# A change to a kernel

A Trainium2 kernel in Tile for eight cores. Each change is traced through the code before it is run; then its result is given, and at the end why.

## The reference

~~~python
import jax, jax.numpy as jnp
from jax import lax
import numpy as np
D_MODEL = 1024
BATCH = 1
SEQ = 1024
DEPTH = 2
N_A_LAYERS = DEPTH // 2
N_B_LAYERS = DEPTH - N_A_LAYERS
CHUNK = 128
GMLP_WIDTH = 2 * D_MODEL
GMLP_GROUPS = 8
N_HEADS = 16
HEAD_DIM = D_MODEL // N_HEADS
D_FF = 4 * D_MODEL
Q_BLOCK = 128
MOD_INIT = 0.5
EPS = 1e-6
kernel_name = "yoco_gmlp_stickbreaking_hybrid"
def _rmsnorm(x, g):
    xf = x.astype(jnp.float32)
    y = xf * lax.rsqrt(jnp.mean(xf * xf, axis=-1, keepdims=True) + EPS)
    return (y * g.astype(jnp.float32)).astype(x.dtype)
def _modulate(h, shift, scale):
    return h * (1 + scale[:, None, :]) + shift[:, None, :]
def _gmlp_mixer(h, w_in, v_norm_g, w_s, b_s, w_out):
    B, S, _ = h.shape
    uv = jax.nn.gelu(h @ w_in, approximate=False)
    u, v = jnp.split(uv, 2, axis=-1)
    v = _rmsnorm(v, v_norm_g)
    n_chunks = S // CHUNK
    v = v.reshape(B, n_chunks, CHUNK, GMLP_GROUPS, GMLP_WIDTH // GMLP_GROUPS)
    w_causal = jnp.tril(w_s)
    z = jnp.einsum("gts,bnsgc->bntgc", w_causal, v) + b_s.T[None, None, :, :, None]
    z = z.reshape(B, S, GMLP_WIDTH)
    return (u * z) @ w_out
def _stick_breaking(q, k, v):
    S = q.shape[2]
    scale = HEAD_DIM ** -0.5
    outs = []
    for blk in range(S // Q_BLOCK):
        t0 = blk * Q_BLOCK
        n_keys = t0 + Q_BLOCK
        qb = q[:, :, t0:n_keys]
        kb = k[:, :, :n_keys]
        vb = v[:, :, :n_keys]
        z = jnp.einsum("bhtd,bhsd->bhts", qb, kb,
                       preferred_element_type=jnp.float32) * scale
        t_pos = t0 + jnp.arange(Q_BLOCK)[:, None]
        s_pos = jnp.arange(n_keys)[None, :]
        causal = s_pos < t_pos
        log_beta = jax.nn.log_sigmoid(z)
        log_keep = jnp.where(causal, jax.nn.log_sigmoid(-z), 0.0)
        between = lax.cumsum(log_keep, axis=3, reverse=True) - log_keep
        weights = jnp.where(causal, jnp.exp(log_beta + between), 0.0)
        outs.append(jnp.einsum("bhts,bhsd->bhtd", weights.astype(vb.dtype), vb))
    return jnp.concatenate(outs, axis=2)
def setup_float32(seed: int = 0) -> dict:
    key = jax.random.key(0)
    ks = jax.random.split(key, 20)
    D = D_MODEL
    W = GMLP_WIDTH
    def nrm(k, shape, s):
        return jax.random.normal(k, shape, jnp.float32) * s
    return {
        "x": nrm(ks[0], (BATCH, SEQ, D), 1.0),
        "c": nrm(ks[1], (BATCH, D), 1.0),
        "mod_w": nrm(ks[2], (DEPTH, D, 6 * D), MOD_INIT * D ** -0.5),
        "mod_b": nrm(ks[3], (DEPTH, 6 * D), 0.02),
        "norm_g": 1.0 + nrm(ks[4], (DEPTH, 2, D), 0.02),
        "mlp_w_up": nrm(ks[5], (DEPTH, D, D_FF), D ** -0.5),
        "mlp_w_down": nrm(ks[6], (DEPTH, D_FF, D), D_FF ** -0.5),
        "a_w_in": nrm(ks[7], (N_A_LAYERS, D, 2 * W), D ** -0.5),
        "a_v_norm_g": 1.0 + nrm(ks[8], (N_A_LAYERS, W), 0.02),
        "a_w_spatial": nrm(ks[9], (N_A_LAYERS, GMLP_GROUPS, CHUNK, CHUNK), CHUNK ** -0.5),
        "a_b_spatial": 1.0 + nrm(ks[10], (N_A_LAYERS, GMLP_GROUPS, CHUNK), 0.02),
        "a_w_out": nrm(ks[11], (N_A_LAYERS, W, D), W ** -0.5),
        "kv_mod_w": nrm(ks[12], (D, 2 * D), MOD_INIT * D ** -0.5),
        "kv_mod_b": nrm(ks[13], (2 * D,), 0.02),
        "kv_norm_g": 1.0 + nrm(ks[14], (D,), 0.02),
        "kv_w": nrm(ks[15], (D, 2 * D), D ** -0.5),
        "k_norm_g": 1.0 + nrm(ks[16], (HEAD_DIM,), 0.02),
        "b_w_q": nrm(ks[17], (N_B_LAYERS, D, D), D ** -0.5),
        "q_norm_g": 1.0 + nrm(ks[18], (N_B_LAYERS, HEAD_DIM), 0.02),
        "b_w_out": nrm(ks[19], (N_B_LAYERS, D, D), D ** -0.5),
    }
def reference_float32(x, c, mod_w, mod_b, norm_g, mlp_w_up, mlp_w_down, a_w_in, a_v_norm_g,
              a_w_spatial, a_b_spatial, a_w_out, kv_mod_w, kv_mod_b, kv_norm_g, kv_w,
              k_norm_g, b_w_q, q_norm_g, b_w_out):
    B, S, D = x.shape
    k_shared = None
    v_shared = None
    for layer in range(DEPTH):
        mod = c @ mod_w[layer] + mod_b[layer]
        sh1, sc1, g1, sh2, sc2, g2 = jnp.split(mod, 6, axis=-1)
        h = _modulate(_rmsnorm(x, norm_g[layer, 0]), sh1, sc1)
        if layer < N_A_LAYERS:
            i = layer
            y = _gmlp_mixer(h, a_w_in[i], a_v_norm_g[i], a_w_spatial[i],
                            a_b_spatial[i], a_w_out[i])
        else:
            j = layer - N_A_LAYERS
            q = (h @ b_w_q[j]).reshape(B, S, N_HEADS, HEAD_DIM)
            q = _rmsnorm(q, q_norm_g[j]).transpose(0, 2, 1, 3)
            o = _stick_breaking(q, k_shared, v_shared)
            y = o.transpose(0, 2, 1, 3).reshape(B, S, D) @ b_w_out[j]
        x = x + g1[:, None, :] * y
        h = _modulate(_rmsnorm(x, norm_g[layer, 1]), sh2, sc2)
        y = jnp.square(jax.nn.relu(h @ mlp_w_up[layer])) @ mlp_w_down[layer]
        x = x + g2[:, None, :] * y
        if layer == N_A_LAYERS - 1:
            kv_shift, kv_scale = jnp.split(c @ kv_mod_w + kv_mod_b, 2, axis=-1)
            hk = _modulate(_rmsnorm(x, kv_norm_g), kv_shift, kv_scale)
            k_all, v_all = jnp.split(hk @ kv_w, 2, axis=-1)
            k_shared = _rmsnorm(k_all.reshape(B, S, N_HEADS, HEAD_DIM),
                                k_norm_g).transpose(0, 2, 1, 3)
            v_shared = v_all.reshape(B, S, N_HEADS, HEAD_DIM).transpose(0, 2, 1, 3)
    return x
_drawn_inputs = setup_float32
def setup_float32(seed=0):
    import zlib
    import numpy as np
    out = dict(_drawn_inputs(seed))
    spreads = {}
    factors = {'norm_g': 2.775,
     'a_v_norm_g': 8.0,
     'a_b_spatial': 7.583,
     'kv_mod_b': 6.496,
     'kv_norm_g': 8.0,
     'k_norm_g': 8.0,
     'q_norm_g': 8.0}
    for name, (base, spread) in spreads.items():
        noise = np.random.default_rng([zlib.crc32(name.encode()), seed]).standard_normal(out[name].shape)
        drawn = base * np.exp(spread * noise) if base else spread * noise
        out[name] = __import__('jax').numpy.asarray(drawn.astype(out[name].dtype))
    for name, factor in factors.items():
        out[name] = (out[name] * factor).astype(out[name].dtype)
    return out
def setup_inputs():
    return {k: jnp.asarray(v).astype(jnp.bfloat16) for k, v in setup_float32(0).items()}
def reference(**inputs):
    out = reference_float32(**{k: v.astype(jnp.float32) for k, v in inputs.items()})
    return jax.tree.map(lambda v: v.astype(jnp.bfloat16), out)
~~~

## The kernel

This version passes the check below.

~~~python
from contextlib import ExitStack
import concourse.bass as bass
from concourse import mybir
from concourse.masks import make_identity
ACT = mybir.ActivationFunctionType
ALU = mybir.AluOpType
ENG = mybir.EngineType
BF = mybir.dt.bfloat16
F16 = mybir.dt.float16
F32 = mybir.dt.float32
G = [list(range(8))]
EPS = 1e-6
ALL8 = ("core_a", "core_b", "hbm")
def input_shard_spec():
    return {
        "mlp_w_up": (None, None, ALL8),
        "mlp_w_down": (None, ALL8, None),
        "a_w_spatial": (None, ALL8, None, None),
        "a_b_spatial": (None, ALL8, None),
        "a_v_norm_g": (None, ALL8),
        "a_w_out": (None, ALL8, None),
        "b_w_q": (None, None, ALL8),
        "b_w_out": (None, ALL8, None),
    }
def kernel(tc, ins, outs):
    nc = tc.nc
    out = outs[0]
    pid = nc.sync.partition_id()
    with ExitStack() as es:
        const = es.enter_context(tc.sbuf_pool(name="const", bufs=1))
        wp = es.enter_context(tc.sbuf_pool(name="wp", bufs=1))
        act = es.enter_context(tc.sbuf_pool(name="act", bufs=2))
        mwp_stack = ExitStack()
        mwp = mwp_stack.enter_context(tc.sbuf_pool(name="mwp", bufs=1))
        pp = es.enter_context(tc.psum_pool(name="pp", bufs=4))
        pa = es.enter_context(tc.psum_pool(name="pa", bufs=2))
        def dep(inst, on, sync):
            kind = mybir.DependencyClass.Sync if sync else mybir.DependencyClass.NoSync
            tc.add_manual_dep(inst.ins, on.ins.name,
                              mybir.DependencyInfo(kind, mybir.DependencyReason.DATA), reason="order")
        def rows128(ap):
            return ap.rearrange("(k p) -> k p", p=128)
        def kp(ap):
            return ap.rearrange("(k p) c -> p k c", p=128)
        mw, modb = {}, {}
        def load_mod(i, src, bsrc, n, off, gate=None, pool=mwp, tag=None):
            mw[i] = pool.tile([128, 8, 128 * n], BF, name=f"mw{i}", tag=tag or f"mw{i}")
            modb[i] = const.tile([8, 128], BF, name=f"modb{i}")
            d = nc.sync.dma_start(out=mw[i][:], in_=kp(src)[:, :, bass.ds(pid * (128 * n) + off, 128 * n)])
            if gate is not None:
                dep(d, gate, True)
            nc.sync.dma_start(out=modb[i][0:n, :], in_=rows128(bsrc[bass.ds(pid * (128 * n) + off, 128 * n)]))
        cvec = const.tile([8, 128], BF, name="cvec")
        vec = const.tile([34, 128], BF, name="vec")
        vec2 = const.tile([32, 128], BF, name="vec2")
        xrow = act.tile([128, 4, 1024], BF, name="xrow", tag="hk", bufs=1)
        xr = const.tile([128, 1024], BF, name="xr")
        w_in = wp.tile([128, 8, 512], BF, name="w_in")
        w_in_d = kp(ins["a_w_in"][0, :, :])
        ws = const.tile([128, 128], BF, name="ws")
        bsp = const.tile([128, 128], BF, name="bsp")
        def load_x(eng, n):
            eng.dma_start(out=xrow[:, 2 * n:2 * n + 2, :],
                          in_=ins["x"][0, 256 * n:256 * n + 256, :].rearrange("(n p) d -> p n d", p=128))
        nc.scalar.dma_start(out=cvec[:], in_=rows128(ins["c"][0, :]))
        load_x(nc.scalar, 0)
        nc.scalar.dma_start(out=vec[32:34, :], in_=rows128(ins["a_v_norm_g"][0, :]))
        nc.scalar.dma_start(out=vec[0:32, :], in_=rows128(ins["norm_g"][:, :, :].flatten()))
        nc.vector.memset(vec2[:], 0.0)
        up, dn = {}, {}
        wqkv = wo = None
        for l in range(1):
            up[l] = wp.tile([128, 8, 512], BF, name=f"up{l}")
            dn[l] = wp.tile([128, 4, 1024], BF, name=f"dn{l}")
        w_out = wp.tile([128, 2, 1024], BF, name="w_out")
        def load_up(l, gate):
            if l == 1:
                up[l] = wp.tile([128, 8, 512], BF, name=f"up{l}")
            dep(nc.sync.dma_start(out=up[l][:], in_=kp(ins["mlp_w_up"][l, :, :])), gate, True)
        def load_dn(l, gate):
            if l == 1:
                dn[l] = wp.tile([128, 4, 1024], BF, name=f"dn{l}")
            dep(nc.sync.dma_start(out=dn[l][:], in_=kp(ins["mlp_w_down"][l, :, :])), gate, True)
        def load_qkv(gate):
            nonlocal wqkv, wo
            t = wp.tile([128, 4096], BF, name="wqkvo", tag="w_in")
            w = wqkv = t[:, 0:3072].rearrange("p (k c) -> p k c", k=8)
            wo = t[:, 3072:4096]
            dep(nc.sync.dma_start(out=w[:, :, 256:384], in_=kp(ins["b_w_q"][0, :, :])), gate, True)
            kvd = kp(ins["kv_w"][:, :])
            for s in range(2):
                nc.sync.dma_start(out=w[:, :, 128 * s:128 * s + 128],
                                  in_=kvd[:, :, bass.ds(pid * 128 + 1024 * s, 128)])
            nc.sync.dma_start(out=wo, in_=ins["b_w_out"][0, :, :])
        ident = const.tile([128, 128], BF, name="ident")
        make_identity(nc, ident[:])
        ident16 = const.tile([128, 128], F16, name="ident16")
        onesD = const.tile([128, 128], BF, name="onesD")
        nc.vector.memset(onesD[:], 1.0 / 1024)
        bones = const.tile([128, 128], BF, name="bones")
        nc.vector.memset(bones[:], 0.0)
        for e in range(2):
            nc.vector.memset(bones[64 * e:64 * e + 64, 64 * e:64 * e + 64], 1.0 / 64)
        def mask(name, dt, op, fill, base, cm):
            t = const.tile([128, 128], dt, name=name)
            nc.gpsimd.memset(t[:], 0.0 if fill else 1.0)
            nc.gpsimd.affine_select(out=t[:], in_=t[:], compare_op=op, fill=fill, base=base,
                                    pattern=[[-cm, 128]], channel_multiplier=cm)
            return t
        tri = mask("tri", BF, ALU.is_ge, 0.0, 0, 1)
        tric = mask("tric", BF, ALU.is_gt, 0.0, 0, -1)
        keepb = mask("keepb", BF, ALU.is_gt, 0.0, 0, -1)
        keep = mask("keep", F16, ALU.is_gt, 0.0, 0, -1)
        nc.gpsimd.tensor_copy(ident16[:], ident[:])
        epsb = const.tile([128, 1], F32, name="epsb")
        nc.vector.memset(epsb[:], EPS)
        mhalf = const.tile([128, 4], F32, name="mhalf")
        nc.gpsimd.memset(mhalf[:], -0.5)
        def ps_mm(dtype=F32, shape=(128, 512)):
            return pp.tile(list(shape), dtype, name="mm")
        def ps_az(dtype=F32, shape=(128, 512)):
            return pa.tile(list(shape), dtype, name="az", bufs=3)
        chain = [None]
        def exchange(dst, src, stream, **word):
            reducing = "reduce" in word
            with tc.collective(replica_groups=G, shared_outs=[dst], shared_ins=[src] if reducing else [],
                               sems=1, stream=stream) as cc:
                inc = cc.remote_dma_broadcast_einops(dst, src, remote_sem=cc.sems[0], **word)
                cc.wait_inc(cc.sems[0], inc, acquire=[dst], acquire_for_writing=[src] if reducing else [])
            if chain[0] is not None:
                dep(cc.last_trigger, chain[0], False)
                if reducing:
                    for ready in cc.barrier_signals:
                        tc.add_manual_dep(ready, chain[0].ins.name,
                                          mybir.DependencyInfo(mybir.DependencyClass.NoSync,
                                                               mybir.DependencyReason.DATA), reason="order")
            chain[0] = cc.last_trigger
            return cc.last_trigger
        def allgather(dst, src, stream):
            return exchange(dst, src, stream, repeat="R p f -> S p R f")
        def rscatter(dst, src, stream):
            return exchange(dst, src, stream, reduce="R p (S a) f -> S p (a f)", op=ALU.add, sizes={"S": 8})
        def alltoall(dst, src, stream):
            return exchange(dst, src, stream, rearrange="R p S f -> S p R f")
        gemv_last = [None, None]
        def gemv(*groups):
            tot = sum(n for _, n in groups)
            i0 = groups[0][0]
            ps = ps_az(F32, (128, 8))
            o = 0
            for i, n in groups:
                for b in range(n):
                    for k in range(8):
                        nc.tensor.matmul(ps[:, o + b:o + b + 1], mw[i][:, k, 128 * b:128 * b + 128], cT[:, k:k + 1],
                                         start=(k == 0), stop=False)
                    nc.tensor.matmul(ps[:, o + b:o + b + 1], modb[i][0:n, :], ident[0:n, b:b + 1],
                                     start=False, stop=True)
                o += n
            return gather_vectors(ps, groups, tot, i0)
        def gather_vectors(ps, groups, tot, i0):
            mine = const.tile([128, tot], F32, name=f"mm_{i0}")
            gemv_last[0] = nc.vector.tensor_copy(mine[:], ps[:, 0:tot])
            every = const.tile([128, 8, tot], F32, name=f"me_{i0}")
            gemv_last[1] = allgather(every[:], mine[:], "s")
            def vectors():
                res, o = [], 0
                for i, n in groups:
                    if len(groups) == 1:
                        flat = every[:].rearrange("p r b -> p (r b)")
                    else:
                        t = const.tile([128, 8, n], F32, name=f"mv_{i}")
                        nc.vector.tensor_copy(t[:], every[:, :, o:o + n])
                        flat = t[:].rearrange("p r b -> p (r b)")
                    res += [flat[:, 8 * v:8 * v + 8] for v in range(n)]
                    o += n
                return res
            return vectors
        c32 = const.tile([128, 8, 32], BF, name="c32")
        nc.vector.memset(c32[:], 0.0)
        sel = const.tile([128, 1], BF, name="sel")
        nc.vector.memset(sel[:], 0.0)
        for j in range(4):
            nc.vector.memset(sel[32 * j:32 * j + 1, :], 1.0)
        def gemv_rows(*groups):
            hls = []
            for i, n in groups:
                ps = ps_az()
                for kk in range(2):
                    for j in range(4):
                        nc.tensor.matmul(ps[32 * j:32 * j + 32, 0:128 * n], c32[:, 4 * kk + j, :], mw[i][:, 4 * kk + j, :],
                                         start=(kk == 0), stop=(kk == 1), skip_group_check=True)
                hl = act.tile([128, 2, 512], BF, name="mhl", tag="relu")
                nc.scalar.copy(hl[:, 0, 0:128 * n], ps[:, 0:128 * n])
                nc.vector.tensor_tensor(hl[:, 1, 0:128 * n], ps[:, 0:128 * n], hl[:, 0, 0:128 * n], ALU.subtract)
                hls.append(hl)
            def columns():
                tot = sum(n for _, n in groups)
                i0 = groups[0][0]
                ps = ps_az(F32, (128, 8))
                o = 0
                for (i, n), hl in zip(groups, hls):
                    for b in range(n):
                        for m in range(2):
                            nc.tensor.matmul(ps[:, o + b:o + b + 1], hl[:, m, 128 * b:128 * b + 128], sel[:],
                                             start=(m == 0), stop=False)
                        nc.tensor.matmul(ps[:, o + b:o + b + 1], modb[i][0:n, :], ident[0:n, b:b + 1],
                                         start=False, stop=True)
                    o += n
                return gather_vectors(ps, groups, tot, i0)
            return columns
        def scaled(dst_name, sc, g):
            a = const.tile([128, 8], F32, name=dst_name)
            nc.vector.scalar_tensor_tensor(a[:], sc, 1.0, g, ALU.add, ALU.mult)
            return a[:]
        xT = []
        pending = {0: [], 1: []}
        def absorb(h, count=8):
            todo, pending[h] = pending[h][:count], pending[h][count:]
            for kind, t, k0, nk in todo:
                x = xT[h][:, k0:k0 + nk, :].rearrange("p k f -> p (k f)")
                if kind == "fold":
                    nc.vector.tensor_tensor(x, x, t, ALU.add)
                else:
                    ps = ps_mm()
                    for r in range(8):
                        nc.tensor.matmul(ps[:, 0:64 * nk], ident[:], t[:, r, :], start=(r == 0), stop=(r == 7))
                    nc.vector.tensor_tensor(x, x, ps[:, 0:64 * nk], ALU.add)
        def rsqrt_act(dst, src, scale):
            nc.scalar.activation(dst, src, ACT.Ln, scale=scale, bias=epsb[:])
            nc.scalar.activation(dst, dst, ACT.Exp, scale=-0.5)
        def lnexp():
            nc.scalar.preload_act_table_set("natural_log_exp_and_others")
        nst = {}
        def norm_a(h, a=None):
            absorb(h)
            sq = act.tile([128, 8, 64], BF, name="nsq", bufs=1)
            nc.scalar.activation(sq[:], xT[h][:], ACT.Square)
            xa = None
            if a is not None:
                xa = act.tile([128, 8, 64], F32, name="nxa", bufs=1)
                nc.vector.tensor_tensor(xa[:], xT[h][:], a.unsqueeze(2).to_broadcast([128, 8, 64]), ALU.mult)
            nst[h] = sq, xa
        def norm_b(h, s=None, split=False):
            sq, xa = nst[h]
            ps = ps_mm(F32, (128, 64))
            for k in range(8):
                nc.tensor.matmul(ps[:], onesD[:], sq[:, k, :], start=(k == 0), stop=(k == 7))
            rstd = act.tile([128, 64], F32, name="nrstd")
            rsqrt_act(rstd[:], ps[:], 1.0)
            own = act.tile([128, 8, 64], BF, name="nown")
            every = act.tile([128, 8, 512], BF, name="nall")
            step = 4 if split else 8
            rb = rstd[:].unsqueeze(1).to_broadcast([128, step, 64])
            for k in range(0, 8, step):
                ks = slice(k, k + step)
                if s is None:
                    nc.vector.tensor_tensor(own[:, ks, :], xT[h][:, ks, :], rb, ALU.mult)
                else:
                    nc.vector.tensor_tensor(xa[:, ks, :], xa[:, ks, :], rb, ALU.mult)
                    nc.vector.tensor_tensor(own[:, ks, :], xa[:, ks, :],
                                            s[:, ks].unsqueeze(2).to_broadcast([128, step, 64]), ALU.add)
                trig = allgather(every[:, :, 64 * k:64 * k + 64 * step], own[:, ks, :].rearrange("p k f -> p (k f)"),
                                 "CDEF"[2 * h + k // 4] if split else "AB"[h])
            return every, trig
        cnt = [0]
        def evict_scaled(dst, ps, g, on_act=True):
            cnt[0] += 1
            if on_act:
                return nc.scalar.activation(dst, ps, ACT.Copy, scale=g)
            return nc.vector.tensor_scalar(dst, ps, g, None, ALU.mult)
        def rf(t):
            return t.rearrange("p (r f) -> p r f", r=8)
        def project(h, lhs, rhss, gate, pieces=(8,), a2a=False, hooks={}, streams=None,
                    on_act=True, split_last=False):
            n = len(rhss)
            last, k0, p = None, 0, 0
            if not isinstance(a2a, tuple):
                a2a = (a2a,) * len(pieces)
            part = act.tile([128, 4096], BF, name="part")
            if any(a2a):
                recv = act.tile([128, 4096], BF, name="recv", tag="hT", bufs=1)
            def piece(t, k0, nk):
                return t[:, 512 * k0:512 * (k0 + nk)].rearrange("p (s f) -> p s f", s=8)
            lead = {1: 1, 2: 3, 4: 2}[n]
            tiles8 = {}
            def matmuls(k, i0, i1):
                if split_last and k == 7:
                    tiles8[k] = ps_mm(F32, (128, 256)), ps_mm(F32, (128, 256))
                    for c in range(2):
                        for i in range(n):
                            nc.tensor.matmul(tiles8[k][c][:], lhs(i, k), rhss[i][:, 256 * c:256 * c + 256],
                                             start=(i == 0), stop=(i == n - 1))
                    return
                if i0 == 0:
                    tiles8[k] = ps_mm()
                for i in range(i0, i1):
                    nc.tensor.matmul(tiles8[k][:], lhs(i, k), rhss[i], start=(i == 0), stop=(i == n - 1))
            for k in range(8):
                if lead == 1:
                    matmuls(k, 0, n)
                elif k < lead:
                    for kk in range(lead if k == 0 else 0):
                        matmuls(kk, 0, n - 1)
                    matmuls(k, n - 1, n)
                else:
                    matmuls(k, 0, n)
                ps = tiles8.pop(k)
                nk, kk = pieces[p], k - k0
                src = piece(part, k0, nk)
                dst, g = src[:, :, 64 * kk:64 * kk + 64], gate[:, k:k + 1]
                if split_last and k == 7:
                    quarters = [q[:].rearrange("p (r f) -> p r f", r=4) for q in ps]
                    nc.vector.tensor_scalar(dst[:, 0:4, :], quarters[0], g, None, ALU.mult)
                    nc.scalar.activation(dst[:, 4:8, :], quarters[1], ACT.Copy, scale=g)
                else:
                    evict_scaled(dst, rf(ps[:]), g, k in on_act if isinstance(on_act, tuple) else on_act and cnt[0] % 2 == 0)
                if kk == nk - 1:
                    stream = streams[p] if streams else "AB"[h]
                    if a2a[p]:
                        red = piece(recv, k0, nk)
                        last = alltoall(red, src, stream)
                    else:
                        red = act.tile([128, 64 * nk], BF, name=f"red{nk}")[:]
                        last = rscatter(red, src, stream)
                    pending[h].append(("a2a" if a2a[p] else "fold", red, k0, nk))
                    k0, p = k + 1, p + 1
                if k in hooks:
                    hooks[k]()
            return last
        def mlp(h, l, every, gate, hooks={}, **kw):
            hid = act.tile([128, 4, 512], BF, name="hid")
            for i in range(4):
                ps = ps_mm()
                for k in range(8):
                    nc.tensor.matmul(rf(ps[:]), up[l][:, k, 128 * i:128 * i + 128],
                                     every[:, :, 64 * k:64 * k + 64], start=(k == 0), stop=(k == 7))
                    if ("up", i, k) in hooks:
                        hooks["up", i, k]()
                r = act.tile([128, 512], F32, name="relu")
                nc.scalar.activation(r[:], ps[:], ACT.Relu)
                nc.vector.tensor_tensor(hid[:, i, :], r[:], r[:], ALU.mult)
                if ("up", i) in hooks:
                    hooks["up", i]()
            return project(h, lambda i, k: dn[l][:, i, 128 * k:128 * k + 128], [hid[:, i, :] for i in range(4)],
                           gate, hooks=hooks, **kw)
        gs = {}
        def gmlp_v(h, hT, hooks={}, ks=range(8)):
            vg = mwp.tile([128, 4, 256], BF, name="vg", bufs=2)
            vss = mwp.tile([128, 4], F32, name="vss", bufs=2)
            for n2 in range(2):
                ps = ps_mm()
                for n in (2 * n2, 2 * n2 + 1):
                    o = ps[:, 256 * (n % 2):256 * (n % 2) + 256]
                    for k in ks:
                        nc.tensor.matmul(o, hT[:, k, 128 * n:128 * n + 128], w_in[:, k, 256:512],
                                         start=(k == ks[0]), stop=(k == ks[-1]))
                    if n in hooks:
                        hooks[n]()
                nc.scalar.activation(vg[:, 2 * n2:2 * n2 + 2, :].rearrange("p a b -> p (a b)"), ps[:], ACT.Gelu)
                for n in (2 * n2, 2 * n2 + 1):
                    sq = mwp.tile([128, 256], BF, name="vsq", bufs=2)
                    if n % 2:
                        nc.scalar.activation(sq[:], vg[:, n, :], ACT.Square, accum_out=vss[:, n:n + 1])
                    else:
                        nc.vector.scalar_tensor_tensor(sq[:], vg[:, n, :], 1.0, vg[:, n, :], ALU.mult, ALU.mult,
                                                       accum_out=vss[:, n:n + 1])
            vse = mwp.tile([128, 8, 4], F32, name="vse", bufs=2)
            trig = allgather(vse[:], vss[:], "s")
            gs[h] = dict(vg=vg, vse=vse, hT=hT, u=mwp.tile([128, 2, 512], BF, name="u", bufs=2),
                         uz=mwp.tile([128, 2, 512], BF, name="uz", bufs=2))
            return trig
        def gmlp_u(h, i, hook=None):
            g = gs[h]
            ps = ps_mm()
            for k in range(8):
                nc.tensor.matmul(ps[:], w_in[:, k, 128 * i:128 * i + 128], g["hT"][:, k, :],
                                 start=(k == 0), stop=(k == 7))
                if k == 3 and hook:
                    hook()
            nc.scalar.activation(g["u"][:, i, :], ps[:], ACT.Gelu)
        def gmlp_s(h):
            g = gs[h]
            vr = mwp.tile([128, 4], F32, name="vr", bufs=2)
            nc.vector.tensor_reduce(vr[:], g["vse"][:].rearrange("p r n -> p n r"), mybir.AxisListType.X, ALU.add)
            nc.gpsimd.tensor_scalar(vr[:], vr[:], 2048 * EPS, None, ALU.add)
            nc.gpsimd.tensor_tensor(vr[:], vr[:], mhalf[:], ALU.pow)
            g["vr"] = vr
            g["wsn"] = mwp.tile([128, 4, 128], BF, name="wsn", bufs=2)
        def gmlp_w(h):
            g = gs[h]
            wsn, vr = g["wsn"], g["vr"]
            for n in range(4):
                nc.vector.tensor_scalar(wsn[:, n, :], wsT[:], vr[:, n:n + 1], 2048 ** 0.5, ALU.mult, ALU.mult)
        def gmlp_z(h, i):
            g = gs[h]
            wsn = g["wsn"]
            if True:
                ps = ps_az()
                for n in range(4):
                    nc.tensor.matmul(ps[:, 128 * n:128 * n + 128], g["vg"][:, n, 128 * i:128 * i + 128],
                                     wsn[:, n, :], start=True, stop=True)
                z = mwp.tile([128, 4, 128], BF, name="zg", bufs=2)
                nc.vector.scalar_tensor_tensor(z[:], ps[:].rearrange("p (n t) -> p n t", n=4),
                                               vecs[:, 32 + i:33 + i],
                                               bsp[:].unsqueeze(1).to_broadcast([128, 4, 128]),
                                               ALU.mult, ALU.add)
                nc.vector.tensor_tensor(g["uz"][:, i, :], z[:].rearrange("p n t -> p (n t)"), g["u"][:, i, :], ALU.mult)
        def gmlp_out(h, **kw):
            uz = gs[h]["uz"]
            return project(h, lambda i, k: w_out[:, i, 128 * k:128 * k + 128], [uz[:, i, :] for i in range(2)],
                           g1_0, **kw)
        qT = const.tile([128, 1024], BF, name="qT")
        kT = const.tile([128, 1024], BF, name="kT")
        vT = const.tile([128, 1032], F32, name="vT")
        dv = const.tile([128, 8, 128], F16, name="dv")
        rk = const.tile([128, 8, 2], F32, name="rk")
        nc.gpsimd.memset(vT[:, 0:8], 0.0)
        gqk = sh1_1 = sc1_1 = g1_1 = sh2_1 = sc2_1 = g2_1 = kv_sh = kv_sc = a1_1 = a2_1 = akv = None
        bqkv = const.tile([128, 3], F32, name="bqkv")
        hl = const.tile([128, 2, 8, 2], BF, name="hl")
        def fold_bias():
            for i, s in enumerate((kv_sh, sh1_1)):
                nc.vector.tensor_copy(hl[:, i, :, 0], s)
                nc.vector.tensor_tensor(hl[:, i, :, 1], s, hl[:, i, :, 0], ALU.subtract)
        def fold_modulation(k):
            if k == 3:
                shift_biases()
            scale_weights(2 * k - 6, 2 * k - 4)
        def shift_biases():
            ps = ps_mm(F32, (128, 3, 2))
            for i in range(3):
                for k in range(8):
                    nc.tensor.matmul(ps[:, i, :], wqkv[:, k, 128 * i:128 * i + 128], hl[:, i // 2, k, :],
                                     start=(k == 0), stop=(k == 7))
            nc.vector.tensor_reduce(bqkv[:], ps[:], mybir.AxisListType.X, ALU.add)
        def scale_weights(k0, k1):
            for k in range(k0, k1):
                nc.scalar.activation(wqkv[:, k, 256:384], wqkv[:, k, 256:384], ACT.Copy, scale=a1_1[:, k:k + 1])
                nc.vector.tensor_scalar(wqkv[:, k, 0:256], wqkv[:, k, 0:256], akv[:, k:k + 1], None, ALU.mult)
        def qkv_proj(i, ps, e, k0, k1):
            for k in range(k0, k1):
                nc.tensor.matmul(rf(ps[:]), wqkv[:, k, 128 * i:128 * i + 128], e[:, :, 64 * k:64 * k + 64],
                                 start=(k == 0), stop=(k == 7))
        def square(ps, i):
            sq = act.tile([128, 512], BF, name="qsq")
            nc.scalar.activation(sq[:], ps[:], ACT.Square, bias=bqkv[:, i:i + 1])
            return sq
        def qk(h, e, mid=None):
            pq = ps_mm()
            for k in range(0, 8, 2):
                qkv_proj(2, pq, e, k, k + 2)
                yield 1
            sq = square(pq, 2)
            ps = ps_mm()
            qkv_proj(0, ps, e, 0, 3)
            yield 1
            ss = ps_az()
            nc.tensor.matmul(ss[:], bones[:], sq[:], start=True, stop=True)
            rs = act.tile([128, 512], F32, name="qrs", bufs=1)
            nc.scalar.activation(rs[:], ss[:], ACT.Ln, bias=epsb[:])
            nc.scalar.activation(rs[:], rs[:], ACT.Exp, scale=-0.5)
            qkv_proj(0, ps, e, 3, 5)
            yield 1
            qkv_proj(0, ps, e, 5, 8)
            yield 1
            sqk = square(ps, 0)
            if mid:
                mid()
            nc.vector.scalar_tensor_tensor(qT[:, 512 * h:512 * h + 512], pq[:], bqkv[:, 2:3], rs[:], ALU.add, ALU.mult)
            nc.vector.tensor_scalar(kT[:, 512 * h:512 * h + 512], ps[:], bqkv[:, 0:1], gqk[:], ALU.add, ALU.mult)
            yield 1
            ks = ps_az(F32, (128, 8))
            for n in range(4):
                nc.tensor.matmul(ks[:, 2 * n:2 * n + 2], sqk[:, 128 * n:128 * n + 128], bones[:, 0:128:64],
                                 start=True, stop=True)
            rsqrt_act(rk[:, 4 * h:4 * h + 4, :].rearrange("p a b -> p (a b)"), ks[:], 1.0)
        def v(h, e):
            pv = ps_mm()
            for k in range(0, 8, 2):
                qkv_proj(1, pv, e, k, k + 2)
                yield 1
            o = 8 + 512 * h
            nc.vector.tensor_scalar(vT[:, o:o + 512], pv[:], bqkv[:, 1:2], None, ALU.add)
            d = act.tile([128, 512], F16, name="dvT", bufs=1)
            nc.vector.tensor_tensor(d[:], vT[:, o - 1:o + 511], vT[:, o:o + 512], ALU.subtract)
            yield 1
            pt = ps_mm(F16, (128, 4, 128))
            for n in range(4):
                nc.tensor.transpose(pt[:, n, :], d[:, 128 * n:128 * n + 128], ident16[:])
            nc.vector.tensor_copy(dv[:, 4 * h:4 * h + 4, :], pt[:])
        sps = {}
        def tiles(h):
            nj = 4 * h + 4
            return [(e, j, max(0, (j - 4 * h) * 128), j >= 4 * h) for j in range(nj - 1, -1, -1) for e in range(2)]
        def softplus(h):
            for e in range(2):
                sps[e] = mwp.tile([128, 8, 512], BF, name=f"sp{e}", tag=("mw1", "sp1")[e])
            for e, j, c0, diag in tiles(h):
                z = ps_az()
                nc.tensor.matmul(z[:, c0:512], kT[64 * e:64 * e + 64, 128 * j:128 * j + 128],
                                 qT[64 * e:64 * e + 64, 512 * h + c0:512 * h + 512], start=True, stop=True)
                nc.scalar.activation(sps[e][:, j, c0:512], z[:, c0:512], ACT.Softplus, scale=rk[:, j, e:e + 1])
                if diag:
                    d = sps[e][:, j, c0:c0 + 128]
                    nc.vector.tensor_tensor(d, d, keepb[:], ALU.mult)
                yield 1
        def sticks(h):
            nj = 4 * h + 4
            order = tiles(h)
            po = pa.tile([128, 512], F32, name="ao", bufs=1)
            acc = [ps_az() for e in range(2)]
            wts = {}
            def av(e, j, c0, diag):
                nc.tensor.matmul(po[64 * e:64 * e + 64, c0:512], dv[:, j, 64 * e:64 * e + 64],
                                 wts.pop((e, j))[:, c0:512],
                                 start=(j == nj - 1), stop=(j == 0), skip_group_check=True)
            for n, (e, j, c0, diag) in enumerate(order):
                if n >= 2:
                    cp = order[n - 2][2]
                    nc.tensor.matmul(acc[e][:, cp:512], tric[:], sps[e][:, j + 1, cp:512], start=False, stop=False,
                                     skip_group_check=True)
                nc.tensor.matmul(acc[e][:, c0:512], tri[:], sps[e][:, j, c0:512], start=(j == nj - 1), stop=(j == 0),
                                 skip_group_check=True)
                wt = act.tile([128, 512], F16, name="wt", bufs=4)
                nc.scalar.activation(wt[:, c0:512], acc[e][:, c0:512], ACT.Exp, scale=-1.0)
                if diag:
                    nc.vector.tensor_tensor(wt[:, c0:c0 + 128], wt[:, c0:c0 + 128], keep[:], ALU.mult)
                wts[e, j] = wt
                if n >= 3 and e == 1:
                    av(*order[n - 3])
                    av(*order[n - 2])
                yield 1
            av(*order[-2])
            av(*order[-1])
            oT = act.tile([128, 512], BF, name="oT")
            nc.vector.tensor_tensor(oT[:], po[:], vT[:, 512 * h + 7:512 * h + 519], ALU.add)
            hold["oT", h] = oT
        def attn_out(h, **kw):
            oT = hold["oT", h]
            return project(h, lambda i, k: wo[:, 128 * k:128 * k + 128], [oT[:]], g1_1, **kw)
        def run(g, n=1000):
            for _ in range(n):
                if next(g, 0) == 0:
                    return
        def final_a(h, k0, nk):
            absorb(h, 1)
            xb = act.tile([128, 8, 64], BF, name="xb")[:, 0:nk, :]
            nc.vector.tensor_copy(xb, xT[h][:, k0:k0 + nk, :])
            for k in range(k0, k0 + nk, 4):
                hold["xb", h, k] = xb[:, k - k0:k - k0 + 4, :]
        def final_b(h, streams, pools):
            pss = []
            for k0 in (0, 4):
                xb = hold["xb", h, k0]
                ps = ps_az(BF, (64, 512))
                for k in range(4):
                    nc.tensor.transpose(ps[:, 128 * k:128 * k + 128], xb[:, k, :], ident[:])
                pss.append(ps)
            for i, (ps, stream, (pool, tag)) in enumerate(zip(pss, streams, pools)):
                rows = act.tile([64, 512], BF, name="rows")
                if i == 0:
                    nc.scalar.copy(rows[:], ps[:])
                else:
                    nc.vector.tensor_copy(rows[:], ps[:])
                fin = pool.tile([64, 8, 512], BF, name="fin", tag=tag, bufs=1)
                allgather(fin[:], rows[:], stream)
                nc.sync.dma_start(
                    out=out[0, 512 * h:512 * h + 512, 512 * i:512 * i + 512].rearrange("(r f) d -> f r d", f=64),
                    in_=fin[:])
        def split_residual(h):
            hi = act.tile([128, 8, 64], BF, name="xhi", tag="nsq", bufs=1)
            nc.vector.tensor_copy(hi[:], xT[h][:])
            lo = act.tile([128, 8, 64], BF, name="xlo", tag="xb")
            nc.vector.tensor_tensor(lo[:], xT[h][:], hi[:], ALU.subtract)
            hold["hl", h] = hi, lo
            hold["fin", h] = act.tile([64, 4, 8, 256], BF, name="fin1", tag="hk", bufs=1)
        def final_piece(h, p, stream):
            kind, t, k0, nk = pending[h].pop(0)
            hi, lo = hold["hl", h]
            ps = [ps_az(F32, (128, 128)) for c in range(nk)]
            parts = [t] if kind == "fold" else [t[:, r, :] for r in range(8)]
            n = len(parts) + 2
            for i in range(n):
                for c in range(nk):
                    lhs = (hi, lo)[i][:, k0 + c, :] if i < 2 else parts[i - 2][:, 64 * c:64 * c + 64]
                    nc.tensor.matmul(ps[c][64 * c:64 * c + 64, :], lhs, ident[:], start=(i == 0), stop=(i == n - 1),
                                     skip_group_check=True)
            rows = act.tile([64, 128 * nk], BF, name=f"rows{nk}", bufs=4)
            nc.vector.tensor_copy(rows[:, 0:128], ps[0][0:64, :])
            if nk == 2:
                nc.scalar.copy(rows[:, 128:256], ps[1][64:128, :])
            fin = hold["fin", h][:, k0 // 2, :, 128 * (k0 % 2):128 * (k0 % 2) + 128 * nk]
            allgather(fin, rows[:], stream)
            if nk == 2 or k0 % 2:
                k0 -= k0 % 2
                nc.sync.dma_start(
                    out=out[0, 512 * h:512 * h + 512, 128 * k0:128 * k0 + 256].rearrange("(r f) d -> f r d", f=64),
                    in_=hold["fin", h][:, k0 // 2, :, :])
        with tc.manual_schedule(engines={ENG.PE, ENG.Activation, ENG.DVE, ENG.SP}):
            hold = {}
            lnexp()
            load_mod(0, ins["mod_w"][0, :, :], ins["mod_b"][0, :], 2, 0)
            load_x(nc.sync, 1)
            nc.sync.dma_start(out=w_in[:, :, 256:512], in_=w_in_d[:, :, bass.ds(pid * 256 + 2048, 256)])
            ones = const.tile([128, 512], BF, name="ones")
            nc.vector.memset(ones[:], 1.0)
            def warm_up(n):
                warm = pa.tile([128, 512], F32, name="ao", bufs=1)
                for _ in range(n):
                    nc.tensor.matmul(warm[:], onesD[:], ones[:], start=True, stop=True)
            warm_up(4)
            cps = ps_az(BF, (128, 64))
            nc.tensor.transpose(cps[:, 0:8], cvec[:], ident[0:8, 0:8])
            cT = const.tile([128, 8], BF, name="cT")
            nc.vector.tensor_copy(cT[:], cps[:, 0:8])
            nc.vector.tensor_copy(c32[:, :, 0], cT[:])
            xss = const.tile([128, 4], F32, name="xss")
            xrs = const.tile([128, 4], F32, name="xrs")
            xps = [[ps_mm(BF, (128, 4, 256)) for _ in range(2)] for m in range(2)]
            def row_square(m):
                for n in (2 * m, 2 * m + 1):
                    sq = mwp.tile([128, 1024], BF, name="xsq", tag="zg", bufs=2)
                    if n % 2 == 0:
                        nc.scalar.activation(sq[:], xrow[:, n, :], ACT.Square, accum_out=xss[:, n:n + 1])
                    else:
                        nc.vector.scalar_tensor_tensor(sq[:], xrow[:, n, :], 1.0, xrow[:, n, :], ALU.mult, ALU.mult,
                                                       accum_out=xss[:, n:n + 1])
                rsqrt_act(xrs[:, 2 * m:2 * m + 2], xss[:, 2 * m:2 * m + 2], 1.0 / 1024)
            def row_scale(m):
                for n in (2 * m, 2 * m + 1):
                    nc.vector.tensor_scalar(xrow[:, n, :], xrow[:, n, :], xrs[:, n:n + 1], None, ALU.mult)
            def row_transpose(m):
                for n in (2 * m, 2 * m + 1):
                    for k in range(8):
                        nc.tensor.transpose(xps[m][k // 4][:, k % 4, 128 * (n % 2):128 * (n % 2) + 128],
                                            xrow[:, n, 128 * k:128 * k + 128], ident[:])
            def row_modulate(m, k, on_act):
                src, dst = xps[m][k // 4][:, k % 4, :], hT0[:, k, 256 * m:256 * m + 256]
                if on_act:
                    nc.scalar.activation(dst, src, ACT.Identity, bias=sh1_0[:, k:k + 1], scale=a1_0[:, k:k + 1])
                else:
                    nc.vector.tensor_scalar(dst, src, a1_0[:, k:k + 1], sh1_0[:, k:k + 1], ALU.mult, ALU.add)
            warm_up(7)
            row_square(0)
            row_scale(0)
            mod0 = gemv((0, 2))
            gate = gemv_last[0]
            for h in (1, 0):
                d = nc.sync.dma_start(out=xr[64 * h:64 * h + 64, :],
                                      in_=ins["x"][0, bass.ds(pid * 64 + 512 * h, 64), :])
                if h == 1:
                    dep(d, gate, True)
            nc.sync.dma_start(out=w_in[:, :, 0:256], in_=w_in_d[:, :, bass.ds(pid * 256, 256)])
            nc.sync.dma_start(out=ws[:], in_=ins["a_w_spatial"][0, 0, :, :])
            nc.sync.dma_start(out=bsp[:], in_=ins["a_b_spatial"][0, 0, :].partition_broadcast(128))
            load_mod(1, ins["mod_w"][0, :, :], ins["mod_b"][0, :], 4, 2048)
            nc.sync.dma_start(out=w_out[:], in_=kp(ins["a_w_out"][0, :, :]))
            nc.sync.dma_start(out=vec2[0:8, :], in_=rows128(ins["kv_norm_g"][:]))
            for e in range(2):
                nc.sync.dma_start(out=vec2[10:11, 64 * e:64 * e + 64], in_=ins["k_norm_g"][:].unsqueeze(0))
                nc.sync.dma_start(out=vec2[11:12, 64 * e:64 * e + 64], in_=ins["q_norm_g"][:, :])
            vps = ps_az(BF, (128, 34))
            nc.tensor.transpose(vps[:], vec[:], ident[0:34, 0:34])
            vecs = const.tile([128, 34], F32, name="vecs")
            nc.vector.tensor_copy(vecs[:], vps[:])
            def ng(l, i):
                o = (2 * l + i) * 8
                return vecs[:, o:o + 8]
            row_transpose(0)
            warm_up(5)
            row_square(1)
            sh1_0, sc1_0 = mod0()
            a1_0 = scaled("a1_0", sc1_0, ng(0, 0))
            hT0 = act.tile([128, 8, 512], BF, name="hT", bufs=1)
            for k in (0, 1, 4, 5, 6, 7):
                row_modulate(0, k, k > 3)
            row_scale(1)
            for k in (2, 3):
                row_modulate(0, k, False)
            for h in range(2):
                t = const.tile([128, 8, 64], F32, name=f"xT{h}")
                xT.append(t)
            rps = ps_az(BF, (128, 8, 128))
            def second_rows():
                for k in range(8):
                    nc.tensor.transpose(rps[:, k, :], xr[:, 128 * k:128 * k + 128], ident[:])
                nc.scalar.copy(xT[1][:], rps[:, :, 64:128])
                norm_a(1, a1_0)
                row_transpose(1)
                for k in range(8):
                    row_modulate(1, k, k > 3)
            def first_exchange():
                hold["x1"], t = norm_b(1, sh1_0)
                nc.vector.tensor_copy(xT[0][:], rps[:, :, 0:64])
            vt0 = gmlp_v(0, hT0, {0: second_rows, 1: first_exchange}, (0, 1, 4, 5, 6, 7, 2, 3))
            wps = ps_az(BF, (128, 128))
            nc.tensor.transpose(wps[:], ws[:], ident[:])
            wsT = const.tile([128, 128], BF, name="wsT")
            nc.vector.tensor_copy(wsT[:], wps[:])
            nc.gpsimd.affine_select(out=wsT[:], in_=wsT[:], compare_op=ALU.is_ge, fill=0.0, base=0,
                                    pattern=[[1, 128]], channel_multiplier=-1)
            mod1 = gemv_rows((1, 4))
            gmlp_u(0, 0)
            def finish1():
                hold["mod1"] = mod1()
                load_up(0, gemv_last[1])
            gmlp_u(0, 1, finish1)
            x1 = hold["x1"]
            hT1 = act.tile([128, 8, 512], BF, name="hk", bufs=1)
            for k in range(8):
                nc.vector.tensor_copy(rf(hT1[:, k, :]), x1[:, :, 64 * k:64 * k + 64])
            gmlp_s(0)
            gmlp_w(0)
            vt1 = gmlp_v(1, hT1, {2: lambda: gmlp_z(0, 0), 3: lambda: gmlp_z(0, 1)})
            load_dn(0, vt1)
            g1_0, sh2_0, sc2_0, g2_0 = hold["mod1"]()
            a2_0 = scaled("a2_0", sc2_0, ng(0, 1))
            p0 = gmlp_out(0, pieces=(4, 2, 2), a2a=True, streams="AGH", hooks={4: lambda: gmlp_s(1)})
            load_mod(2, ins["mod_w"][1, :, :], ins["mod_b"][1, :], 3, 0, gate=p0, pool=wp, tag="up1")
            load_mod(4, ins["mod_w"][1, :, :], ins["mod_b"][1, :], 3, 3072, pool=wp, tag="dn1")
            gmlp_w(1)
            gmlp_u(1, 0)
            gmlp_z(1, 0)
            gmlp_u(1, 1)
            gmlp_z(1, 1)
            absorb(0, 2)
            lnexp()
            norm_a(0, a2_0)
            def m0():
                hold["m0"], t = norm_b(0, sh2_0, split=True)
            t = gmlp_out(1, hooks={0: m0}, on_act=(0, 2, 3, 5, 6))
            def start2():
                hold["mod2"] = gemv_rows((2, 3), (4, 3))
            def finish2():
                hold["mod2"] = hold["mod2"]()
            def start3():
                hold["mod3"] = gemv_rows((3, 2))
            def finish3():
                hold["mod3"] = hold["mod3"]()
            load_mod(3, ins["kv_mod_w"][:, :], ins["kv_mod_b"][:], 2, 0, gate=t, tag="mw0")
            load_qkv(t)
            def n1():
                hold["m1"], t = norm_b(1, sh2_0)
                load_up(1, t)
            p0 = mlp(0, 0, hold["m0"], g2_0, hooks={("up", 0): start2, ("up", 1, 6): finish2, ("up", 3): lambda: norm_a(1, a2_0), 1: n1, 4: start3, 6: finish3}, pieces=(4, 4), streams="KL")
            load_dn(1, p0)
            def q0():
                hold["q0"], t = norm_b(0)
            def vectors1():
                nonlocal gqk, sh1_1, sc1_1, g1_1, sh2_1, sc2_1, g2_1, kv_sh, kv_sc, a1_1, a2_1, akv
                sh1_1, sc1_1, g1_1, sh2_1, sc2_1, g2_1 = hold["mod2"]()
                kv_sh, kv_sc = hold["mod3"]()
                a1_1 = scaled("a1_1", sc1_1, ng(1, 0))
                a2_1 = scaled("a2_1", sc2_1, ng(1, 1))
                vps2 = ps_az(BF, (128, 32))
                nc.tensor.transpose(vps2[:], vec2[:], ident[0:32, 0:32])
                vecs2 = const.tile([128, 32], F32, name="vecs2")
                nc.vector.tensor_copy(vecs2[:], vps2[:])
                gqk = const.tile([128, 1], F32, name="gqk")
                nc.vector.scalar_tensor_tensor(gqk[:], vecs2[:, 10:11], 0.125, vecs2[:, 11:12], ALU.mult, ALU.mult)
                akv = scaled("akv", kv_sc, vecs2[:, 0:8])
                fold_bias()
            mlp(1, 0, hold["m1"], g2_0, hooks={("up", 3): lambda: norm_a(0), 1: q0, 2: vectors1,
                       **{k: (lambda k=k: fold_modulation(k)) for k in (3, 4, 5, 6)}},
                     pieces=(4, 2, 2), a2a=(False, True, True), streams="BIJ", split_last=True)
            g = qk(0, hold["q0"])
            run(g, 4)
            absorb(1, 2)
            run(g, 1)
            norm_a(1)
            run(g, 2)
            hold["q1"], _ = norm_b(1, split=True)
            vg0 = v(0, hold["q0"])
            run(g, 1)
            run(vg0, 2)
            run(g)
            nc.scalar.preload_act_table_set("softplus")
            sg = softplus(0)
            run(vg0, 1)
            run(sg, 2)
            run(vg0, 2)
            st, g, vg1 = sticks(0), qk(1, hold["q1"]), v(1, hold["q1"])
            for _ in range(3):
                run(sg, 2)
                run(g, 1)
            run(sg)
            run(g, 2)
            run(vg0)
            lnexp()
            run(st, 2)
            for _ in range(3):
                run(g, 1)
                run(st, 1)
            for _ in range(2):
                run(vg1, 1)
                run(st, 1)
            run(g)
            run(st, 1)
            run(vg1, 1)
            run(st)
            nc.scalar.preload_act_table_set("softplus")
            sg = softplus(1)
            run(vg1, 1)
            run(sg, 2)
            warm_up(3)
            def fill(k):
                run(sg, 1 if k < 3 else 2)
                if k > 3:
                    warm_up(1)
            attn_out(0, pieces=(4, 4), a2a=(False, True), streams="GH", on_act=False, hooks={k: (lambda k=k: fill(k)) for k in range(8)})
            run(vg1, 1)
            run(sg)
            lnexp()
            warm_up(4)
            sg = sticks(1)
            run(sg, 2)
            run(vg1)
            run(sg, 5)
            norm_a(0, a2_1)
            run(sg, 1)
            hold["m0"], t = norm_b(0, sh2_1, split=True)
            run(sg)
            def m1n():
                hold["m1"], t = norm_b(1, sh2_1)
            mlp(0, 1, hold["m0"], g2_1, hooks={("up", 0, 4): lambda: attn_out(1, pieces=(4, 4), a2a=(False, True), streams="GH"),
                                                    ("up", 3): lambda: norm_a(1, a2_1), 1: m1n})
            def last(p):
                return lambda: final_piece(1, p, "WXYZ"[p])
            mlp(1, 1, hold["m1"], g2_1,
                hooks={("up", 0): lambda: split_residual(1), ("up", 2): lambda: final_a(0, 0, 8),
                       ("up", 3): lambda: final_b(0, "ST", ((wp, "up0"), (wp, "dn0"))),
                       5: last(0), 7: last(1)},
                pieces=(2, 2, 2, 2), a2a=True, streams="UVPQ", split_last=True)
            last(2)()
            last(3)()
        mwp_stack.close()
~~~

## The check

Each version is built for the chip and then run in the instruction-level simulator with its race detector on. The run must end, and the outputs must be finite and agree with the reference within bounds. A version can fail by a data race, a semaphore race, a deadlock, NaN or inf, wrong values, a read of memory that it has not written, or a refusal by the build. The simulator fills memory that was never written with NaN and refuses most reads of bytes that still belong to an earlier tile. Tile gives a tile its slot at its first write; tiles of one tag take their slots in the order in which the code first writes them, while other ready work may be reordered; a deadlock over slots is found when the kernel is built.

## Change 1, to the kernel above

~~~diff
--- before.py
+++ after.py
@@ -543,7 +543,7 @@
                 if next(g, 0) == 0:
                     return
         def final_a(h, k0, nk):
-            absorb(h, 1)
+            absorb(h)
             xb = act.tile([128, 8, 64], BF, name="xb")[:, 0:nk, :]
             nc.vector.tensor_copy(xb, xT[h][:, k0:k0 + nk, :])
             for k in range(k0, k0 + nk, 4):
@@ -823,7 +823,8 @@
             def m1n():
                 hold["m1"], t = norm_b(1, sh2_1)
             mlp(0, 1, hold["m0"], g2_1, hooks={("up", 0, 4): lambda: attn_out(1, pieces=(4, 4), a2a=(False, True), streams="GH"),
-                                                    ("up", 3): lambda: norm_a(1, a2_1), 1: m1n})
+                                                    ("up", 3): lambda: norm_a(1, a2_1), 1: m1n},
+                pieces=(4, 4), streams="KL")
             def last(p):
                 return lambda: final_piece(1, p, "WXYZ"[p])
             mlp(1, 1, hold["m1"], g2_1,
~~~

### Trace

1. The diff, in order.
 - `final_a`: `absorb(h, 1)` becomes `absorb(h)`, so `count` goes from 1 to 8. It touches `pending[0]`, the `red` tiles and `xT[0]`.
 - `mlp(0, 1, ...)`: gains `pieces=(4, 4), streams="KL"`. It touches slices of `part`, the tile name (`red4` instead of `red8`), the collective streams (K and L instead of A) and one further collective with `sems=1`.

2. Argument routing. `mlp` has `**kw`, and passes `hooks` and `kw` on to `project`. `a2a=False` becomes `(False,) * 2`, so `any(a2a)` is false and no `recv` tile (tag "hT") is made. `split_last` stays False. The nested `attn_out(1, ...)` has its own kwargs, so "GH" stays with it.

3. Loop over k, with n = 4 and `lead` = 2.
 - k=0: `matmuls(0,0,3)`, `matmuls(1,0,3)`, then the last term for k=0. nk=4, kk=0, src is `part[:, 0:2048]` viewed as [128, 8, 256], dst is columns 0:64.
 - k=1: dst is columns 64:128, then hook 1 (`m1n`) runs.
 - k=3: kk=3 equals nk-1, stream is "K", `red` is [128, 256], and the fold entry is (red, 0, 4). Then k0=4, p=1.
 - k=7: src is `part[:, 2048:4096]`, kk=3, stream is "L", entry (red, 4, 4).
 The index `pieces[p]` is never read with p=2, since the loop ends there.

4. Shapes of the reduction. `"R p (S a) f -> S p (a f)"` with S=8 gives a=1 and f=256, so each rank receives 256 columns, equal to 64*4. The source has 8 x 256 columns, which fill half of `part` without touching the other half. Dtypes stay BF.

5. Does the fold now leave half of the residual out? `pending[0]` before this call: `attn_out(0)` left two entries, and `norm_a(0, a2_1)` took both with `absorb(h)`. So it holds exactly the two folds. `final_a(0, 0, 8)` calls `absorb(h)`, which takes `[:8]`: first `xT[0][:, 0:4, :]`, then `xT[0][:, 4:8, :]`, each 256 columns against a 256-column tile. With the old count of 1, chunks 4..7 would have missed their sum; the first hunk supplies it. The copy to `xb` follows both adds on DVE over the same tile, an ordering Tile tracks.

6. Slots of `red4` in `act` (bufs=2). First writes in order: `mlp(0,0)` r1, r2; `mlp(1,0)` r3; `attn_out(0)` r4; `attn_out(1)` r5; now r6 and r7. r6 needs r4 gone, which `norm_a(0, a2_1)` absorbed before this call. r7 needs r5, written by the hook at ("up", 0, 4) and absorbed by `norm_a(1, a2_1)` at ("up", 3), ahead of `project`. Could r7 wait on something later? r6 is not its predecessor in that slot, so nothing read only in `final_a` holds it up. The tag already exists with the same size, and `red8` still exists through `gmlp_out(1)`; no growth in SBUF.

7. Ordering of collectives. At k=1 `norm_b(1, sh2_1)` issues B; at k=3 K; at k=7 L. `chain` puts each trigger after the previous one, and the ready signals of K and L after B and K. B needs `norm_a(1)`, done at ("up", 3), which needs only `attn_out(1)`'s exchanges. K needs evictions 0..3, L needs 4..7. No edge leads back from B to K, so no cycle appears.

8. Do peers write `red4` while a reader remains? `shared_outs=[dst]` and the barrier signals cover r6 and r7, whose earlier readers are DVE adds placed before. `acquire_for_writing=[src]` names each half of `part`; two reductions out of one `part` is also what `mlp(0, 0)` issues on K and L. Those were absorbed long before, by `norm_a(0)` inside `mlp(1, 0)`, so K and L carry no unfinished earlier use. Each call opens its own `sems=1`; the allocator of those is left out.

9. `part` has two slots: `attn_out(1)`, then this call, then `mlp(1,1)`. That last one takes `attn_out(1)`'s slot, whose exchanges `norm_a(1)` already waited for. L therefore does not gate it.

10. Engines. No new instruction kind: one more `tensor_tensor` add on DVE with SBUF operands, starting at partition 0. PSUM use is unchanged; the fold branch takes no `ps_mm`.

11. Weighing. The riskiest access is the second fold into `xT[0][:, 4:8, :]`, which `absorb(h)` now makes before the `xb` copy. Slots, shapes and triggers all close. Forecast: the version should pass, with a small remainder for collective internals not shown.

Verdict before the run: it passes the check (chance of passing: 92 in 100).

### Result

The version passed the check.

## Why change 1 passed

A near version gave wrong values:

~~~text
AssertionError: relative error 2.244419e-01 > 2e-2
assert 0.2244418666567318 < 0.02
~~~

From that version to this one:

~~~diff
--- before.py
+++ after.py
@@ -544,5 +544,5 @@
                     return
         def final_a(h, k0, nk):
-            absorb(h, 1)
+            absorb(h)
             xb = act.tile([128, 8, 64], BF, name="xb")[:, 0:nk, :]
             nc.vector.tensor_copy(xb, xT[h][:, k0:k0 + nk, :])
~~~

The change splits the feed-forward reduction of `mlp(0, 1, ...)` from one fold of 8 chunks into two folds of 4. After the call `pending[0]` therefore holds two entries, `(red, 0, 4)` and `(red, 4, 4)`. The easiest place to break is the consumer: `final_a(0, 0, 8)` is the last code that takes from `pending[0]`, and with `absorb(h, 1)` it would take one entry only.

`absorb(h)` keeps it right. Its default `count=8` takes both, so chunks 0 to 3 and 4 to 7 of `xT[0]` get their sum before `nc.vector.tensor_copy(xb, ...)`.

The near version differs by that line alone. With `absorb(h, 1)`, chunks 4 to 7 keep the residual from before the last feed-forward. `final_b` then writes them as columns 512 to 1023 of output rows 0 to 511, a quarter of the output without its last term. That is finite and wrong, as "relative error 2.244419e-01 > 2e-2" says. The message names no element, so the place comes from the code, and the rule (take as many entries as `pieces` made) comes from the code too.

The added exchange holds as well: `red4` slots are free by then, and `chain` orders K after B and L after K.

The trace in hindsight. Step 5 decided it: it counted two entries in `pending[0]` and saw that a count of 1 would leave chunks 4 to 7 without their sum, which agrees with the near version's error. Step 8 is wrong about the direction of the transfer: it asks whether peers write `red4`, but a broadcast with `reduce=` is a read, in which each core pulls its slice from all 8 cores' `part` into its own `red4`. The remote operand is therefore `part`, which `shared_ins=[src]` and `acquire_for_writing=[src]` name. The verdict does not turn on this. Recounted: `red4` is first written by `mlp(0, 0)` twice, then once each by `mlp(1, 0)`, `attn_out(0)` and `attn_out(1)`, so the new tiles are the sixth and seventh, in the slots of the fourth and fifth, both absorbed earlier. Step 8 left the semaphore allocator open as unprinted, and step 11 the collective internals; the pass settles both for the simulator only. A run on a chip: not run.

To carry over. When a reduction is split into more pieces that are queued for a later consumer, check that the consumers of that queue together take as many entries as the new `pieces` tuple makes, above all where a consumer has an explicit count and nothing after it to take the rest.
